# A change to a kernel

A Trainium2 kernel in Tile. Each change is traced through the code before it is run; then its result is given, and at the end why.

## The inputs

From the reference program:

~~~python
D_MODEL = 2048
BATCH = 1
SEQ = 256
DEPTH = 1
N_MIXERS = 3
N_HEADS = 16
HEAD_DIM = D_MODEL // N_HEADS
D_FF = 4 * D_MODEL
CONV_WIDTH = 31
MOBA_BLOCK = 256
MOBA_TOPK = 3
MOBA_Q_CHUNK = 16
FOX_Q_BLOCK = 128
NORM_EPS = 1e-6
NEG_INF = -1e30
LAYER_MIXERS = tuple(i % N_MIXERS for i in range(DEPTH))
N_CONV = LAYER_MIXERS.count(0)
N_MOBA = LAYER_MIXERS.count(1)
N_FOX = LAYER_MIXERS.count(2)
kernel_name = 'hybrid_conv_moba_fox_decoder'
_drawn_inputs = setup_inputs
def setup_inputs(seed: int = 0) -> dict:
    key = jax.random.key(seed)
    ks = iter(jax.random.split(key, 32))
    d = D_MODEL
    sd = d ** -0.5
    return {
        'x': _normal(next(ks), (BATCH, SEQ, d), 1.0),
        'c': _normal(next(ks), (BATCH, d), 1.0),
        'norm1_g': 1.0 + _normal(next(ks), (DEPTH, d), 0.02),
        'norm2_g': 1.0 + _normal(next(ks), (DEPTH, d), 0.02),
        'mod_w': _normal(next(ks), (DEPTH, d, 6 * d), 0.5 * sd),
        'mod_b': _normal(next(ks), (DEPTH, 6 * d), 0.02),
        'mlp_w1': _normal(next(ks), (DEPTH, d, D_FF), sd),
        'mlp_w2': _normal(next(ks), (DEPTH, D_FF, d), D_FF ** -0.5),
        'conv_w_in': _normal(next(ks), (N_CONV, d, 2 * d), sd),
        'conv_b_in': _normal(next(ks), (N_CONV, 2 * d), 0.02),
        'conv_dw_w': _normal(next(ks), (N_CONV, CONV_WIDTH, d), CONV_WIDTH ** -0.5),
        'conv_dw_b': _normal(next(ks), (N_CONV, d), 0.02),
        'conv_ln_g': 1.0 + _normal(next(ks), (N_CONV, d), 0.02),
        'conv_ln_b': _normal(next(ks), (N_CONV, d), 0.02),
        'conv_w_out': _normal(next(ks), (N_CONV, d, d), sd),
        'conv_b_out': _normal(next(ks), (N_CONV, d), 0.02),
        'moba_w_qkv': _normal(next(ks), (N_MOBA, d, 3 * d), sd),
        'moba_q_g': 1.0 + _normal(next(ks), (N_MOBA, HEAD_DIM), 0.02),
        'moba_k_g': 1.0 + _normal(next(ks), (N_MOBA, HEAD_DIM), 0.02),
        'moba_w_o': _normal(next(ks), (N_MOBA, d, d), sd),
        'fox_w_in': _normal(next(ks), (N_FOX, d, 4 * d + N_HEADS), sd),
        'fox_b_f': 2.0 + _normal(next(ks), (N_FOX, N_HEADS), 0.5),
        'fox_q_g': 1.0 + _normal(next(ks), (N_FOX, HEAD_DIM), 0.02),
        'fox_k_g': 1.0 + _normal(next(ks), (N_FOX, HEAD_DIM), 0.02),
        'fox_w_o': _normal(next(ks), (N_FOX, d, d), sd),
    }
def setup_inputs(seed=0):
    import zlib
    import numpy as np
    out = dict(_drawn_inputs(seed))
    spreads = {}
    factors = {'norm1_g': 4.607,
     'norm2_g': 3.335,
     'conv_b_in': 4.783,
     'conv_ln_g': 4.246,
     'conv_ln_b': 4.767,
     'conv_b_out': 2.942,
     'conv_dw_b': 7.004}
    for name, (base, spread) in spreads.items():
        noise = np.random.default_rng([zlib.crc32(name.encode()), seed]).standard_normal(out[name].shape)
        drawn = base * np.exp(spread * noise) if base else spread * noise
        out[name] = jnp.asarray(drawn.astype(out[name].dtype))
    for name, factor in factors.items():
        out[name] = (out[name] * factor).astype(out[name].dtype)
    return out
~~~

## The kernel

This version passes the check below. Parts that the changes do not touch are left out, as marked.

~~~python
from contextlib import ExitStack
from itertools import chain
import concourse.bass as bass
import concourse.tile as tile
from concourse import mybir
from concourse._compat import with_exitstack
F32 = mybir.dt.float32
F32R = mybir.dt.float32r
AF = mybir.ActivationFunctionType
ALU = mybir.AluOpType
PSUM = bass.MemoryType.PSUM
P = 128
T = 256
D = 2048
KT = D // P
FF = 4 * D
QUARTERS = FF // D
# ... lines 18 to 29 left out
SH1, SC1, G1, SH2, SC2, G2 = range(6)
# ... lines 31 to 33 left out
COLS += [w * KT + k for w in (SH2, G2) for k in range(KT)]
RAW = 5
FIRST = 4
PE_TILES = (0, 1, 2, 9, 10, 12, 14, 15)
CONV_AT = {9: (0,), 10: (1,), 11: (2,), 12: (9,), 13: (10,), 14: (12,), 15: (14,)}
ADVANCE = {7: 24, 8: 34, 9: 34, 10: 34, 11: 34, 12: 32, 13: 37, 14: 99}
SHIFT = 2
COPY_AT = {8: 0, 9: 1, 10: 2, 11: 9, 12: 10, 13: 12}
PADDING = 960
UNSHIFTED = 7
LATE_IN = [0] * 8 + [4, 4, 4, 4, 4, 3, 2, 7]
LATE_OUT = [1, 1, 2, 2, 2, 2, 1, 1]
COLS_IN = 4
URGENT = 400
HELD = 8
EARLY_U = 5
UNSCALED = 2
# ... lines 51 to 60 stand in the diff
SUMS = {"R": "C", "Q": "A", "U": "B"}
PLACES = [[(10, (0, 0)), (19, (0, 1)), (28, (0, 2))]]
PLACES += [[(7, (c - 1, 3)), (14, (c, 0)), (21, (c, 1)), (28, (c, 2))] for c in range(1, CHUNKS - 1)]
PLACES[-1] += [(28, (CHUNKS - 2, 3))]
PLACES += [[(0, (CHUNKS - 1, n)) for n in range(4)]]
@with_exitstack
def conv_block(ctx: ExitStack, tc: tile.TileContext, x, vec, dwq, c_row, mod_r, mod_c, w_first, w_in, w_out, w1, w2, out):
    nc = tc.nc
    const = ctx.enter_context(tc.tile_pool(name="const", bufs=1))
    wts = ctx.enter_context(tc.tile_pool(name="wts", bufs=1))
    acts = ctx.enter_context(tc.tile_pool(name="acts", bufs=1))
    scratch = ctx.enter_context(tc.tile_pool(name="scratch", bufs=1, space=bass.MemoryType.DRAM))
    tmp = ctx.enter_context(tc.tile_pool(name="tmp", bufs=2))
    ps = ctx.enter_context(tc.tile_pool(name="ps", bufs=2, space=PSUM))
# ... lines 75 to 83 left out
    def col(name, j=0, n=1):
# ... lines 85 to 95 left out
    nc.gpsimd.memset(ones, 1.0)
    c_silu = const.tile([P, KT], F32, name="c_silu")
    def clear_ends(ub):
        nc.gpsimd.memset(ub[:, 0:PAD], 0.0)
        nc.gpsimd.memset(ub[:, PAD + T :], 0.0)
    for ub in ubufs:
        clear_ends(ub)
    for i in range(2):
        p = ps.tile([P, 2, 2 * T], F32, name="mm", bufs=2)
        for n in range(2):
            at = 8 * i + 4 * n
            nc.tensor.matmul(p[:, n, :], ones[0:1, :], cond[0:1, at : at + 4, :], start=True, stop=True)
        nc.scalar.activation(cond[:, 8 * i : 8 * i + 8, :].rearrange("p k n -> p (k n)"), p.rearrange("p a b -> p (a b)"), AF.Silu)
    cb = cond.rearrange("p k n -> p (k n)")
    nc.scalar.activation(c_silu, col("c", 0, KT), AF.Silu)
    state = {"used": 0}
    modc = const.tile([P, 6 * KT], F32, name="modc")
    for w in (SC1, G1, SC2, G2):
        nc.vector.tensor_scalar(col("modb", w * KT, KT), col("modb", w * KT, KT), 1.0, None, op0=ALU.add)
    amps = {w: const.tile([P, KT], F32, name=f"amp{w}") for w in (SC1, SC2)}
    warm = const.tile([P, 2], F32, name="warm")
    other = warm[:, 1:2]
    def table(func, after):
        nc.scalar.activation(warm[:, 0:1], after, func)
    table(AF.Abs_reciprocal_sqrt, cond[:, KT - 1, 0:1])
    def urgent():
        return tc.high_priority(offset=URGENT)
    HALF = KT // 2
    raw = {}
    parts = {}
    shown = {}
    order = []
    waiting = {"raw": 0, "first": 0, "vec": 0, "x": 0}
    room = {"raw": RAW + 1, "first": FIRST + 1, "vec": 1, "x": 0}
    todo = []
    def source(key):
# ... lines 132 to 134 left out
        if kind == "col":
# ... lines 136 to 142 left out
        if kind == "up":
            return w1[key[1], key[2], key[3]]
        if kind == "down":
# ... lines 146 to 151 left out
    def top_up():
        while todo and waiting[home(todo[0])] < room[home(todo[0])]:
            key = todo.pop(0)
# ... lines 155 to 160 left out
            elif tag == "x":
                raw[key] = x_pool.tile([P, KT, T], F32, name="x1")
            else:
                raw[key] = v2
                with tc.issue_after(state["load"].ins):
                    state["load"] = nc.sync.dma_start(dwq_sb, dwq)
            with tc.issue_after(state["load"].ins) if "load" in state else ExitStack():
                if key in SPLIT_LOADS or key[0] == "down" or key[0] == "up" and key[1:3] not in [(0, n) for n in range(4)]:
                    first_half = nc.sync.dma_start(raw[key][:, 0:HALF], source(key)[:, 0:HALF])
                    with tc.issue_after(first_half.ins):
                        state["load"] = nc.sync.dma_start(raw[key][:, HALF:], source(key)[:, HALF:])
                else:
                    state["load"] = nc.sync.dma_start(raw[key], source(key))
    def take(key):
        assert order[state["used"]] == key, (order[state["used"]], key)
# ... lines 176 to 178 left out
        return raw.pop(key)
    def split_w(key, engine):
        w = take(key)
        if key[:2] == ("up", 0) and key[2] < UNSCALED:
            shown[key] = w
        halves = []
        for h in range(2):
# ... lines 186 to 188 left out
            with tc.issue_after(state["silu"]) if key == ("out", 1, 1) else ExitStack():
                state["w_hi"] = nc.scalar.activation(hi, w[:, ks, :], AF.Copy).ins
            by = nc.vector if key == ("in", HELD, 0) and h == 0 else engine
            with tc.issue_after(state["e_end"]) if key[0] == "out" and engine is nc.vector else ExitStack():
                end = by.tensor_tensor(lo, w[:, ks, :], hi.bitcast(F32), op=ALU.subtract)
            if by is nc.gpsimd:
                state["pool"] = end.ins
            halves.append((hi, lo))
        parts[key] = halves
    def split_act(dst, src, on_act=True):
        if on_act:
            state["hi_end"] = nc.scalar.activation(dst[:, :, 0:T], src, AF.Copy).ins
        else:
            nc.vector.tensor_copy(dst[:, :, 0:T], src)
        state["lo_end"] = nc.vector.tensor_tensor(dst[:, :, T : 2 * T], src, dst[:, :, 0:T].bitcast(F32), op=ALU.subtract).ins
# ... lines 204 to 233 left out
    def turn(k2):
        b = two()
        nc.vector.transpose(b.rearrange("p a t -> p (a t)"), pair_of(xs, k2).rearrange("p a t -> p (a t)"))
        nc.sync.dma_start(turned[2 * k2 : 2 * k2 + 2].rearrange("k p t -> p k t"), b)
    last_on = {}
    def ordered(engine, op):
        with tc.issue_after(last_on[engine]) if engine in last_on else ExitStack():
            last_on[engine] = op().ins
    def on_dve_next(call, *args, **kw):
        ordered("dve", lambda: call(*args, **kw))
    def on_act_next(*args, **kw):
        ordered("act", lambda: nc.scalar.activation(*args, **kw))
    def flip(dst, src):
        on_dve_next(nc.vector.transpose, dst, src)
    def store_blocks(t, b):
        flat = scratch.tile([4, 32, 4, P], F32, name="flat", bufs=4)
        ordered("act", lambda: nc.scalar.dma_start(flat.rearrange("a i g m -> (a i) (g m)"), b))
        return flat
    def load_blocks(w, flat):
        ordered("act", lambda: nc.scalar.dma_start(w.rearrange("p (a m) -> p a m", a=4), flat.rearrange("a i g m -> (i g) a m")))
# ... lines 254 to 259 left out
    def u_high(dst, t, w):
        hi, _, src = views(dst, t, w)
        on_act_next(hi, src, AF.Copy)
    def u_low(dst, t, w):
        hi, lo, src = views(dst, t, w)
        on_dve_next(nc.vector.tensor_tensor, lo, src, hi.bitcast(F32), op=ALU.subtract)
    def new_u(chunk):
        if chunk == CHUNKS - 1:
            return mp.tile([P, 4, 2 * T], F32R, name="s", bufs=5)
        return mp.tile([P, 4, 2 * T], F32R, name="u2", bufs=2)
    def flat_two():
        return two().rearrange("p a t -> p (a t)")
    def combine(a, b):
        a, b = [w.rearrange("p (k n) -> p k n", k=4) for w in (a, b)]
        for part in range(2):
# ... lines 275 to 284 left out
            nc.vector.tensor_tensor(b, a, block(0, 0), op=ALU.add)
# ... lines 286 to 289 left out
            keep("Q", a)
    def quad_key(chunk, s, name):
        q, h = divmod(chunk, 2)
        return ("up", q, 4 * h + "ABPC".index(name), s)
    def left_of(name, k):
        if name in combos:
            return [combos[name][:, k, n : n + P] for n in (0, P)]
        t, kh = {"A": (0, 0), "B": (0, 1), "U": (1, 1), "P": (1, 0)}[name]
        at = HALF * kh + k
        return [hl[at // 2][:, at % 2, n : n + P] for n in (t * P, T + t * P)]
    def down_order(chunk):
        return (0, 1) if chunk == 0 else (1, 0)
    events = []
    for at, places in enumerate(PLACES):
        slots = [("slot", at + 1, name, s, a) for s, name in SLOTS for a in range(2)]
        done = 0
        for upto, (chunk, n) in places:
# ... lines 307 to 318 stand in the diff
            return []
        ev = events[j]
        if ev[0] == "down":
            _, chunk, n, c, a = ev
            return [("down", chunk // 2, 2 * n + chunk % 2, c)] if a == 0 else []
        keys = []
        if ev[4] == 0 and ev[2] in "ABC":
            keys.append(quad_key(ev[1], ev[3], ev[2]))
        return keys
    def needs_sum(j):
        if j < len(events) and events[j][0] == "slot" and events[j][2] in "RU" and events[j][4] == 0:
            return [quad_key(events[j][1], events[j][3], SUMS[events[j][2]])]
        return []
    held_raw = {}
# ... lines 333 to 336 left out
    def script():
# ... lines 338 to 344 left out
        for j, ev in enumerate(events):
            if j + AHEAD < len(events):
                yield fresh(needs(j + AHEAD) + needs_sum(j + AHEAD + 1))
            yield at_event.get(ev, [])
    e_tiles = []
    def load_e(chunk, s):
        key = quad_key(chunk, s, "P")
        for a in range(2):
            ks = slice(a * HALF, (a + 1) * HALF)
            nc.gpsimd.dma_start(e_tiles[s][:, ks], source(key)[:, ks])
        for a in range(2):
            ks = slice(a * HALF, (a + 1) * HALF)
            nc.gpsimd.dma_start(e_tiles[s][:, ks], source(quad_key(chunk, s, "A"))[:, ks], accum_op=ALU.add)
    def weights_of(ev):
        ks = slice(ev[4] * HALF, (ev[4] + 1) * HALF)
        if ev[0] == "down":
            _, chunk, n, c, a = ev
            return raw_of(("down", chunk // 2, 2 * n + chunk % 2, c))[:, ks]
        _, chunk, name, s, a = ev
        if name in "PRU":
            return e_tiles[s][:, ks]
        return raw_of(quad_key(chunk, s, {"Q": "A"}.get(name, name)))[:, ks]
    def add_weights(ev):
        _, chunk, name, s, a = ev
        ks = slice(a * HALF, (a + 1) * HALF)
        total, other_one = e_tiles[s][:, ks], raw_of(quad_key(chunk, s, SUMS[name]))[:, ks]
        if name == "Q":
            on_dve_next(nc.vector.tensor_tensor, other_one, total, other_one, op=ALU.subtract)
        else:
            on_dve_next(nc.vector.tensor_tensor, total, total, other_one, op=ALU.add)
    def prepare(j):
        if j >= len(events):
            return
        ev = events[j]
        with urgent():
            w = weights_of(ev)
            hi = wts.tile([P, HALF, P], F32R, name="hi", bufs=6)
            lo = wts.tile([P, HALF, P], F32R, name="lo", bufs=6)
            on_act_next(hi, w, AF.Copy)
            if j + 1 < len(events) and events[j + 1][0] == "slot" and events[j + 1][2] in SUMS:
# ... lines 385 to 401 stand in the diff
        spare = ps.tile([P, 2, 2 * T], F32, name="mm", bufs=2)
        accs = [ps_two().rearrange("p a t -> p (a t)") for _ in range(2)]
        banks = {"A": whole[:, 0, :], "R": whole[:, 1, :], "P": accs[0], "U": accs[0], "Q": accs[1]}
        banks["B"], banks["C"] = [ps.tile([P, 512], F32, name=name, bufs=1) for name in ("small", "row")]
        sp, sa, s2, s4, b1, b2, b3 = room_two
        tasks = {}
        flats = []
        def at_tick(j, *fns):
            tasks.setdefault(j, []).extend(fns)
        jobs_down = [(chunk, n) for chunk in range(CHUNKS) for n in range(4)]
        def sums_of(job):
            chunk, n = job
            if job == jobs_down[-1]:
                return [(0, slice(0, 512), whole[:, 0, :])] + [(1, slice(h * T, h * T + T), accs[h][:, 0:T]) for h in range(2)]
            at = jobs_down.index(job) - (4 * CHUNKS - 6)
            p = whole if at > 0 and at % 2 else spare
            return [(t, slice(0, 512), p[:, t, :]) for t in range(2)]
        def y_at(n, t, cs):
            return y[:, t, 512 * n + cs.start : 512 * n + cs.stop]
        def preload(job):
            for t, cs, p in sums_of(job):
                on_act_next(p, y_at(job[1], t, cs), AF.Copy)
        def dve(*args, **kw):
            return lambda: on_dve_next(tt, *args, **kw)
        def turn(j, ticks, dst, t, b, w):
            stored, loaded, relu, high, low = ticks
            at_tick(j + stored, lambda: flats.append(store_blocks(t, b)))
            at_tick(j + loaded, lambda: load_blocks(w, flats.pop(0)))
            at_tick(j + relu, lambda: square_relu(w))
            at_tick(j + high, lambda: u_high(dst(), t, w))
            at_tick(j + low, lambda: u_low(dst(), t, w))
        def u_of(chunk, g):
            def tile_of():
                if u2[chunk][g] is None:
                    u2[chunk][g] = new_u(chunk)
                return u2[chunk][g]
            return tile_of
        def after_slot(j, chunk, name):
            def late(usual, at_end):
                return [usual if chunk < CHUNKS - 1 else at_end]
            if name == "U" and chunk < CHUNKS - 1:
                at_tick(j + 1, lambda: load_e(chunk + 1, 1))
            if name == "P":
                at_tick(j + 1, lambda: on_act_next(sp, banks["P"], AF.Copy))
            if name == "A":
# ... lines 447 to 464 stand in the diff
                for kk, w in enumerate(parts.pop(ev)):
                    three(banks[name], left_of(name, 4 * s + 2 * a + kk), w, s == a == kk == 0, s == a == kk == 1)
            state["mm_end"] = state["three_end"]
            if s == a == 1:
                after_slot(j, chunk, name)
            if (name, s, a) == ("U", 0, 1) and chunk < CHUNKS - 1:
                at_tick(j + 1, lambda: load_e(chunk + 1, 0))
        def down(j, ev):
            _, chunk, n, c, a = ev
            job = (chunk, n)
            steps = [(4 * c + 2 * a + kk, w, r) for kk, w in enumerate(parts[ev]) for r in sums_of(job)]
            if job == jobs_down[-1]:
                if (c, a) != (down_order(chunk)[-1], 1):
                    return
                steps = [(4 * c + 2 * a + kk, w, r) for r in sums_of(job)
                         for c in down_order(chunk) for a in range(2) for kk, w in enumerate(parts["down", chunk, n, c, a])]
            with tc.issue_after(state["mm_end"].ins):
                for k, w, (t, cs, p) in steps:
                    m = u2[chunk][k // 4][:, k % 4, :]
                    three(p, [m[:, x : x + P] for x in (t * P, T + t * P)], [x[:, cs] for x in w],
                          chunk == 0 and k == 0, (k // 4, k % 4) == (down_order(chunk)[-1], 3), False)
            state["mm_end"] = state["three_end"]
            if (c, a) == (down_order(chunk)[-1], 1):
                after_down(j, job)
        def after_down(j, job):
            chunk, n = job
            at = jobs_down.index(job)
            if chunk < CHUNKS - 1:
                for t, cs, p in sums_of(job):
                    at_tick(j + 1, lambda t=t, cs=cs, p=p: on_act_next(y_at(n, t, cs), p, AF.Copy))
                ready = [at + 1] if at < 4 * CHUNKS - 6 else [at + 2]
            else:
                j += n == 0
                for t, cs, p in sums_of(job):
                    at_tick(j + 1, lambda t=t, cs=cs, p=p: finish_y(n, t, cs, p))
                ready = [at + 2]
            for nxt in ready:
                if nxt < len(jobs_down) and jobs_down[nxt][0]:
                    at_tick(j + 2, lambda nxt=nxt: preload(jobs_down[nxt]))
        def finish_y(n, t, cs, p):
# ... lines 505 to 513 stand in the diff
        for j, ev in enumerate(events):
            prepare(j + AHEAD)
            with urgent():
                for fn in tasks.pop(j, ()):
                    fn()
                for key in at_event.get(ev, []):
                    ordered("dve", lambda: mod_col(key[1]))
            if ev[0] == "slot":
# ... lines 522 to 538 stand in the diff
                    fn()
    row_ps = []
    pending = []
    def mod_chunk(nb, kg):
        w = take(("mod", nb, kg))
        group = next(g for g in GROUPS if nb in g)
        b = group.index(nb)
        begin, end = b == 0 and kg == 0, b == len(group) - 1 and kg == 3
        if begin:
            mod_finish()
            row_ps.append(ps.tile([P, 512], F32, name="row", bufs=1))
        for k in range(4):
            state["row_end"] = nc.tensor.matmul(
                row_ps[0][32 * k : 32 * k + 32, :], cz[:, 4 * kg + k, 3 - b : 35 - b], w[:, 4 * k : 4 * k + 4, :],
                start=begin, stop=end,
            )
        if end:
            r = tmp.tile([P, 512], F32, name="rowsb", bufs=1)
            with urgent(), tc.issue_after(state["hi_end"]):
                nc.scalar.activation(r, row_ps.pop(), AF.Copy)
            pending.append(([4 * nb for nb in group], 4, r))
    def shift_row(at, w):
        if at == 0:
            row_ps.append(ps.tile([P, 512], F32, name="row", bufs=1))
# ... lines 563 to 568 left out
    def fold_shift():
# ... lines 570 to 572 left out
        with urgent():
            nc.scalar.activation(r[:, 0 : n * P], row_ps.pop()[:, 0 : n * P], AF.Copy)
            for j in range(n):
                nc.tensor.matmul(p[:, j : j + 1], r[:, j * P : (j + 1) * P], col("pick", 0, 1), start=True, stop=True)
            nc.scalar.activation(shc, p[:, 0:n], AF.Copy)
    def mod_bias(at, n, src):
        cs = slice(at, at + n)
        which, k = divmod(at, KT)
        if which in amps:
            g = col("n1g" if which == SC1 else "n2g", k, n)
            nc.vector.tensor_tensor(src, src, col("modb", at, n), op=ALU.add)
            nc.vector.tensor_tensor(amps[which][:, k : k + n], src, g, op=ALU.mult)
        else:
            return nc.vector.tensor_tensor(modc[:, cs], src, col("modb", at, n), op=ALU.add)
    def mod_finish():
        while pending:
            ats, nj, r = pending.pop(0)
            n = len(ats)
            p = ps.tile([P, 512], F32, name="row", bufs=1)
            with urgent():
                for j in range(nj):
                    state["fold_end"] = nc.tensor.matmul(
                        p[:, n * j : n * j + n], r[:, j * P : (j + 1) * P], col("pick", 0, n), start=True, stop=True
                    )
                for b, at in enumerate(ats):
                    with tc.issue_after(state["lo_end"]) if "lo_end" in state else ExitStack():
                        mod_bias(at, nj, p[:, 0 : nj * n].rearrange("p (j n) -> p n j", n=n)[:, b, :])
    def mod_col_halves(at):
        w = take(("col", at))
        which, k = divmod(at, KT)
        accs = [modc[:, at : at + 1], other]
# ... lines 604 to 608 left out
        in_order(lambda: nc.vector.scalar_tensor_tensor(
            accs[0], accs[0], other, col("modb", at), op0=ALU.add, op1=ALU.add
        ))
        if which in amps:
            in_order(lambda: nc.vector.tensor_tensor(amps[which][:, k : k + 1], accs[0], col("n1g", k), op=ALU.mult))
    def mod_col(at):
        w = take(("col", at)).rearrange("p k n -> p (k n)")
        which, k = divmod(at, KT)
        acc = modc[:, at : at + 1]
        if which == SH2 and "cond" in state:
            n = HALF * P
            for half, total in zip(state["cond"], (acc, rest2[:, k : k + 1])):
# ... lines 621 to 623 left out
        with tc.issue_after(state["e_end"]) if "e_end" in state else ExitStack():
            nc.vector.scalar_tensor_tensor(w, w, 1.0, cb, op0=ALU.mult, op1=ALU.mult, accum_out=acc)
        if which in amps:
            return nc.vector.scalar_tensor_tensor(
                amps[which][:, k : k + 1], acc, col("modb", at), col("n1g", k), op0=ALU.add, op1=ALU.mult
# ... lines 629 to 637 left out
    def mcol(which, k):
        return modc[:, which * KT + k : which * KT + k + 1]
    def column_sum(p, tiles, first=True, last=True):
        for i, s in enumerate(tiles):
            nc.tensor.matmul(
                p, ones, s, start=first and i == 0, stop=last and i == len(tiles) - 1
            )
    def inverse_root(ms, src, scale, r, then=None):
# ... lines 646 to 652 left out
        nc.vector.scalar_tensor_tensor(ms, src, EPS / scale, q, op0=ALU.add, op1=ALU.mult)
        nc.vector.scalar_tensor_tensor(r, ms, 3.0 / scale, guess, op0=ALU.subtract, op1=ALU.mult)
        return r
    def rms_factor(total, ms, r, times=1):
        return inverse_root(ms, total, 1.0 / (times * D), r)
# ... lines 658 to 665 left out
    def spread(r):
        return r[:, None, :].to_broadcast([P, 2, T])
# ... lines 668 to 670 left out
        return hl[k2]
    def scaled(k2, r):
        n = two()
        nc.vector.tensor_tensor(n, pair_of(xs, k2), spread(r), op=ALU.mult)
        return n
    def modulate(k2, n, sh, sc, h):
        for c in range(2):
            k = 2 * k2 + c
            nc.scalar.activation(h[:, c, :], n[:, c, :], AF.Identity, scale=amps[sc][:, k : k + 1], bias=mcol(sh, k))
        split_act(new_hl(k2), h)
    def squares(src, s=None):
        s = cp.tile([P, 4, T], F32, name="sq", bufs=1) if s is None else s
        nc.scalar.activation(s, src, AF.Square)
# ... lines 684 to 690 stand in the diff
        return job[0] == "up" and job[2] > 1
    quota = {("in", i): n for i, n in enumerate(LATE_IN)}
    quota.update({("out", i): LATE_OUT[i] for i in range(HALF)})
    after = {}
    for job in jobs:
        n = quota.get(job, 0)
# ... lines 697 to 706 stand in the diff
        return [("first", k) for k in ks]
    for k in range(KT):
        order += by_col(k) + held_w(k)
    order += [jobs[HELD] + (0,), ("vec", 0), jobs[HELD] + (1,)]
    parts_early = [("out", 1, 0)]
    for n, job in enumerate(jobs):
        if n >= HELD and n < len(jobs) - 1:
            order += [jobs[n + 1] + (c,) for c in range(2) if jobs[n + 1] + (c,) not in order]
        if n == len(jobs) - 1:
            plan = script()
            order += chain(*[next(plan) for _ in range(AHEAD)])
        if n == KT - 1:
            order += parts_early
        if job == ("out", 0):
            order += [("x", 0)]
        order += after[job]
    order += chain(*plan)
    def splits(job):
        for c in range(2):
            if job + (c,) in parts_early:
                continue
            on_pool = job[0] == "in" or job in POOLED
            with urgent():
                split_w(job + (c,), nc.gpsimd if on_pool else nc.vector)
    def evac(p, cs=slice(0, 2), out=None):
        t1 = two()[:, cs, :]
        t2 = two()[:, cs, :] if out is None else out
        nc.scalar.activation(t1, p[:, cs, T : 2 * T], AF.Copy)
        nc.vector.tensor_tensor(t2, p[:, cs, 0:T], t1, op=ALU.add)
# ... lines 736 to 759 left out
    for _ in range(2):
        p = ps.tile([P, 2, 2 * T], F32, name="mm", bufs=2)
        held += [pair(p[:, n, :]) for n in range(2)]
    held += [ps.tile([P, 2, T], F32, name="acc", bufs=2) for _ in range(2)]
    held += [pair(ps.tile([P, 512], F32, name=name, bufs=1)) for name in ("small", "row")]
    def in_order(op):
        with tc.issue_after(state["dve"].ins) if "dve" in state else ExitStack():
            state["dve"] = op()
    def first_mm(k, h):
        w = take(("first", k))
        with tc.issue_after(state["step_end"].ins) if k else ExitStack():
# ... lines 771 to 777 left out
    def take_col(at):
        if ("col", at) in SPLIT_LOADS:
# ... lines 780 to 786 left out
    for k in range(KT):
# ... lines 788 to 802 left out
        state["hi_end"] = nc.scalar.activation(hl[k // 2][:, c, 0:T], h, AF.Copy).ins
# ... lines 804 to 821 left out
    def tap_of(ct, j):
        return u[ct][:, j : j + T], col("dww", ct * TAPS + j)
    def tap(out, acc, ct, j):
        s, w = tap_of(ct, j)
        if j == 0:
            nc.vector.tensor_scalar(out, s, w, col("dwb", ct), op0=ALU.mult, op1=ALU.add)
        elif acc is None and ct < UNSHIFTED:
            nc.vector.tensor_scalar(out, s, w, None, op0=ALU.mult)
        elif acc is None:
            nc.vector.scalar_tensor_tensor(out, s, w, state["small"][:, T : 2 * T], op0=ALU.mult, op1=ALU.add)
        else:
            nc.vector.scalar_tensor_tensor(out, s, w, acc, op0=ALU.mult, op1=ALU.add)
    def join(out, acc, s):
        nc.vector.tensor_tensor(out, acc, s, op=ALU.add)
# ... lines 836 to 844 left out
    def stream():
        tail = iter(())
        for ct in on_dve:
            steps = conv_steps(ct)
            for _ in range((TAPS - 1) // 2):
# ... lines 850 to 853 left out
            for _ in tail:
                yield
            tail = steps
        for _ in tail:
            yield
    conv_taps = stream()
    def advance(n):
        for _ in range(n):
# ... lines 862 to 869 left out
    def add_shift(tiles, n):
        by = state["small"][:, None, T : 2 * T].to_broadcast([P, n, T])
        nc.vector.tensor_tensor(tiles, tiles, by, op=ALU.add)
    def sum_round(pairs, first=False, last=()):
        for n, tiles in enumerate(zip(*pairs)):
            for m, t in enumerate(tiles):
                g = 2 * n + m
                state["stats_end"] = nc.tensor.matmul(
                    state["small"][32 * g : 32 * g + 32, 0:T], ones[:, 0:32], t, start=first, stop=m in last,
# ... lines 879 to 883 left out
    def fold_stats(sums):
        st = ps.tile([P, 2, 2 * T], F32, name="mm", bufs=2)
        for n in range(2):
            nc.tensor.matmul(st[:, n, 0:T], col("fold", n * P, P), sums, start=True, stop=False)
        return st
    def add_stats(st, pairs, last):
        for n, (d, q) in enumerate(pairs):
            stop = last and n == len(pairs) - 1
# ... lines 892 to 894 left out
    def copy_wide(ct, both=True):
        wides[ct] = cp.tile([P, 4, T + 28], F32, name="wide", bufs=2)
        for q in range(4):
            for g in range(4):
                dst = wides[ct][32 * q : 32 * q + 32, g, :]
                src = u[ct][32 * g : 32 * g + 32, q : q + T + 28]
                if both and (g % 2 or (q, g) == (3, 2)):
                    state["copied"] = nc.vector.tensor_copy(dst, src).ins
# ... lines 903 to 905 left out
    def make_diag(ct):
        diags[ct] = cp.tile([P, 32, 32], F32, name="diag", bufs=2)
        at = PE_TILES.index(ct)
        with tc.issue_after(state["pool"]):
            nc.gpsimd.tensor_tensor(
                diags[ct],
                col("same", 0, 32)[:, None, :].to_broadcast([P, 32, 32]),
                dwq_sb[:, 32 * at : 32 * at + 32][:, :, None].to_broadcast([P, 32, 32]),
                op=ALU.mult,
            )
    def pe_conv(ct, sq=None):
        wide = wides.pop(ct)
        diag = diags.pop(ct)
        p = ps.tile([P, 2, 2 * T], F32, name="mm", bufs=2)[:, 0, 0:T] if sq is None else ps_two()[:, 0, :]
        if sq is not None:
            nc.tensor.matmul(p, col("ident", 0, P), state["shift"], start=True, stop=False)
# ... lines 922 to 927 left out
        with urgent():
            if ct == 14:
                nc.vector.scalar_tensor_tensor(cv(ct), p, col("dwb", ct), state["shift"], op0=ALU.add, op1=ALU.add)
            elif sq is None:
                nc.scalar.activation(cv(ct), p, AF.Identity, bias=col("dwb", ct))
            else:
                nc.vector.tensor_scalar(cv(ct), p, col("dwb", ct), None, op0=ALU.add)
                nc.scalar.activation(sq, p, AF.Square, bias=col("dwb", ct))
    def gate(i, t2):
        sg = two()[:, 0, :]
        state["sg"] = nc.scalar.activation(sg, t2[:, 1, :], AF.Sigmoid, bias=col("b_in", KT + i))
        u[i] = ubufs[i % len(ubufs)]
        nc.vector.scalar_tensor_tensor(
            u[i][:, PAD : PAD + T], t2[:, 0, :], col("b_in", i), sg, op0=ALU.add, op1=ALU.mult
# ... lines 942 to 947 left out
    with urgent():
        split_w(jobs[HELD] + (0,), nc.gpsimd)
        take(("vec", 0))
        with tc.issue_after(state["w_hi"]):
            gate(0, held[0])
        for i in range(1, 6):
            gate(i, held[i])
        with tc.issue_after(state["sg"].ins):
            split_w(jobs[HELD] + (1,), nc.gpsimd)
        with tc.issue_after(state["w_hi"]):
            gate(6, held[6])
        gate(7, held[7])
    advance(ADVANCE[HELD - 1])
    for n, job in enumerate(jobs):
        if n < HELD:
            continue
        for ct in CONV_AT.get(n, ()) + ((15,) if n == KT - 1 else ()):
            make_diag(ct)
# ... lines 966 to 973 stand in the diff
            with tc.issue_after(state["sg"].ins) if n == HELD else ExitStack():
                copy_wide(COPY_AT[n], False)
        if n == KT - 1:
            for key in parts_early:
                split_w(key, nc.gpsimd)
        kind, i = job[0], job[-1]
        if kind == "out" and i > 0:
            p = ps_two()
        elif not by_tokens(job):
            p = ps.tile([P, 2, 2 * T], F32, name="mm", bufs=2)
        if by_tokens(job) and i == 2:
            sums = ps.tile([P, 2, 2 * T], F32, name="mm", bufs=2)
        plain = kind == "up" and job[1] == 0 and i < UNSCALED
        if job == ("up", 0, 0):
            mm(p, 0, job + (0,), xa, range(SIDE))
            for at in range(2 * UNSCALED):
                shift_row(at, shown.pop(("up", 0, at // 2, at % 2)))
# ... lines 991 to 993 left out
        elif job in K_OUTER:
# ... lines 995 to 997 left out
        elif kind == "in":
            rows = list(after[job]) if i < KT - 1 else []
# ... lines 1000 to 1002 left out
            for c in range(2) if i < KT - 1 else (1, 0):
                for ks in (range(HALF), range(HALF, KT)):
                    mm(p, c, job + (c,), hl, ks, i == KT - 1)
                    with tc.issue_after(state["mm_end"].ins):
# ... lines 1007 to 1015 left out
        if kind == "in":
# ... lines 1017 to 1027 left out
            for ct in CONV_AT.get(n, ()):
                with tc.issue_after(state["mm_end"].ins):
                    mix(ct)
            advance(ADVANCE.get(n, 0))
            if n == KT - 2:
                with tc.issue_after(state["mm_end"].ins):
# ... lines 1034 to 1038 left out
            with tc.issue_after(state["conv_end"].ins):
                stats(2)
            with tc.issue_after(state["stats_end"].ins):
# ... lines 1042 to 1045 left out
            table(AF.Abs_reciprocal_sqrt, sq[:, 2, 0:1])
            sums = two()[:, 0, :]
            rows = after[job][COLS_IN:]
            with urgent(), tc.issue_after(state["conv_end"].ins):
                sum_round([(cv(k), sq[:, k - 12, :]) for k in (12, 13)], last=(1,))
                sum_round([(cv(14), sq[:, 2, :])], last=(0,))
                nc.scalar.activation(sums, state["small"][:, 0:T], AF.Copy)
            with tc.issue_after(state["stats_end"].ins):
                mods(rows[:1])
            with urgent(), tc.issue_after(state["row_end"].ins):
                st = fold_stats(sums)
                add_stats(st, [(cv(15), sq15[:, 1, :])], True)
            conv_pool.__exit__(None, None, None)
            early_scope.__exit__(None, None, None)
# ... lines 1060 to 1065 stand in the diff
            top_up()
            with tc.issue_after(state["sum_end"].ins):
                mods(rows[1:-1])
            nc.vector.tensor_tensor(gb, modc[:, G1 * KT : G1 * KT + KT], col("b_out", 0, KT), op=ALU.mult)
            with urgent():
                mu = cvp.tile([P, T], F32, name="mu")
                mu2 = cvp.tile([P, T], F32, name="mu2")
                factor = ps.tile([P, 512], F32, name="small", bufs=1)
                ms = factor[:, T : 2 * T]
                nc.scalar.activation(mu, st[:, 0, 0:T], AF.Copy, scale=1.0 / D)
                nc.scalar.activation(mu2, st[:, 0, 0:T], AF.Square, scale=1.0 / D)
                nc.vector.scalar_tensor_tensor(ms, st[:, 1, 0:T], 1.0 / D, mu2, op0=ALU.mult, op1=ALU.subtract)
                r = inverse_root(ms, ms, 1.0, factor[:, 0:T], AF.Silu)
            for k2 in range(HALF):
                e = two()
                f = ps_two()
                with urgent():
                    nc.gpsimd.tensor_tensor(e, pair_of(cvs, k2), spread(mu), op=ALU.subtract)
                    state["e_end"] = nc.vector.tensor_tensor(e, e, spread(r), op=ALU.mult).ins
                    for c in range(2):
                        k = 2 * k2 + c
                        with tc.issue_after(state["hi_end"]) if k2 else ExitStack():
                            state["silu"] = nc.scalar.activation(
                                f[:, c, :], e[:, c, :], AF.Silu, bias=col("lnb", k), scale=col("lng", k)
                            ).ins
                    split_act(new_hl(k2), f, k2 % 2 == 0)
            state["e_end"] = state["lo_end"]
            with tc.issue_after(state["row_end"].ins):
# ... lines 1094 to 1098 left out
            mp = ctx.enter_context(tc.tile_pool(name="mlp", bufs=1, side="right"))
            shz = mp.tile([P, KT, 32], F32, name="u2", bufs=2)
            nc.gpsimd.memset(shz, 0.0)
            u2 = [[None] * 2 for _ in range(CHUNKS)]
            combos = {}
            turned = scratch.tile([KT, P, T], F32, name="turned")
            xa = [None] * HALF
            continue
        if kind == "out":
# ... lines 1108 to 1111 left out
            with urgent():
# ... lines 1113 to 1115 left out
                nc.vector.tensor_tensor(xp, t2, xp, op=ALU.add)
            ss = two()
            nc.scalar.activation(ss, xp, AF.Square)
            if i == 0:
                nc.gpsimd.tensor_tensor(sqacc, ss[:, 0, :], ss[:, 1, :], op=ALU.add)
            elif i < HALF - 1:
                for c in range(2):
                    nc.gpsimd.tensor_tensor(sqacc, sqacc, ss[:, c, :], op=ALU.add)
# ... lines 1124 to 1129 left out
            if i % 2 == 0:
                four = mp.tile([P, 4, 2 * T], F32R, name="s", bufs=5)
            xa[i] = four[:, 2 * (i % 2) : 2 * (i % 2) + 2, :]
            split_act(xa[i], a)
            turn(i)
            if i == IN_PSUM[0]:
                state["cond"] = []
                for h in range(2):
                    half = ps.tile([P, 2, 2 * T], F32, name="mm", bufs=2).rearrange("p a b -> p (a b)")
                    nc.scalar.activation(half, cb[:, h * HALF * P : (h + 1) * HALF * P], AF.Copy)
                    state["cond"].append(half)
            if i == IN_PSUM[-1] + 1:
                del state["cond"]
            mods(after[job])
            if i == HALF - 2:
                table(AF.Abs_reciprocal_sqrt, ss[:, 0, 0:1])
            if i == HALF - 1:
                mod_finish()
                cs = slice(SH2 * KT, SH2 * KT + KT)
                nc.vector.tensor_tensor(rest2, rest2, col("modb", SH2 * KT, KT), op=ALU.add)
                nc.vector.tensor_tensor(modc[:, cs], modc[:, cs], rest2, op=ALU.add)
                nc.scalar.activation(shz[:, :, 0], modc[:, SH2 * KT : SH2 * KT + KT], AF.Copy)
# ... lines 1152 to 1155 left out
        elif kind == "up":
# ... lines 1157 to 1164 left out
                    for c in range(2):
                        at = 2 * i + c
                        nc.scalar.activation(t2[:, c, :], t2[:, c, :], AF.Relu, bias=shc[:, at : at + 1])
                    nc.vector.tensor_tensor(a, t2, t2, op=ALU.mult)
                if i == 0:
                    u2[0][0] = new_u(0)
                split_act(u2[0][0][:, 2 * i : 2 * i + 2, :], a)
            elif i == 3:
                u2[0][1] = new_u(0)
                with urgent():
                    for t in range(2):
                        flip(room_two[4 + t], sums[:, t, :])
            mods(after[job])
            if i == 1:
# ... lines 1179 to 1184 stand in the diff
    mlp()
def kernel(x, c, norm1_g, norm2_g, mod_w, mod_b, mlp_w1, mlp_w2, conv_w_in, conv_b_in, conv_dw_w,
           conv_dw_b, conv_ln_g, conv_ln_b, conv_w_out, conv_b_out, **unused):
    import numpy as np
    import concourse.bacc as bacc
    from concourse.bass_utils import run_bass_kernel_spmd
    def cols(a):
        return np.asarray(a).reshape(-1, P).T
    def blocks(w):
        kk, n = w.shape
        return np.ascontiguousarray(w.reshape(kk // D, KT, P, n // P, P).transpose(3, 0, 2, 1, 4))
    dww = np.asarray(conv_dw_w)[0].reshape(TAPS, KT, P).transpose(2, 1, 0).reshape(P, KT * TAPS)
    taps = np.zeros((32, D), np.float32)
    taps[:TAPS] = np.asarray(conv_dw_w)[0]
# ... lines 1199 to 1205 left out
    mod_c = m.T.reshape(6 * KT, P, D)[COLS]
# ... lines 1207 to 1235 left out
    out = nc.dram_tensor("out", (P, 2, D), F32, kind="ExternalOutput").ap()
# ... lines 1237 to 1240 left out
    return np.ascontiguousarray(y.transpose(1, 0, 2).reshape(T, D))[None]
~~~

## The check

Each version is built for the chip and then run in the instruction-level simulator with its race detector on. The run must end, and the outputs must be finite and agree with the reference within bounds. A version can fail by a data race, a semaphore race, a deadlock, NaN or inf, wrong values, a read of memory that it has not written, or a refusal by the build. The simulator fills memory that was never written with NaN and refuses most reads of bytes that still belong to an earlier tile. Tile gives a tile its slot at its first write; tiles of one tag take their slots in the order in which the code first writes them, while other ready work may be reordered; a deadlock over slots is found when the kernel is built.

## Change 1, to the kernel above

~~~diff
--- before.py
+++ after.py
@@ -51,10 +51,9 @@
 K_OUTER = [("out", 0), ("up", 0, 1)]
 SIDE = 14
 SPLIT_LOADS = [("col", SC1 * KT + KT - 1), ("col", SH1 * KT + KT - 1), ("first", KT - 1)]
-POOLED = [("out", i) for i in range(6)] + [("up", 0, 1), ("up", 0, 2)]
+POOLED = [("out", i) for i in range(6)]
 IN_PSUM = range(1, 6)
-LATE_GATE = {("up", 0): [1, 1, 2, 2]}
-GATES_EARLY = 6
+GATES = [3, 3, 3, 3, 2, 2]
 CHUNKS = 8
 AHEAD = 5
 SLOTS = [(0, name) for name in "PRCAQB"] + [(1, "P"), (0, "U")] + [(1, name) for name in "RCAQBU"]
@@ -307,12 +306,10 @@
             events += slots[done:upto] + [("down", chunk, n, c, a) for c in down_order(chunk) for a in range(2)]
             done = upto
     at_event = {}
-    gates_left = [("col", G2 * KT + k) for k in range(GATES_EARLY, KT)]
-    for chunk in range(CHUNKS - 2):
-        at_event["down", chunk, 1, down_order(chunk)[0], 0] = [gates_left.pop(0)]
-    for n in (2, 3):
-        for a in range(2):
-            at_event["down", CHUNKS - 2, n, 1, a] = [gates_left.pop(0)]
+    gates_left = [("col", G2 * KT + k) for k in range(KT)]
+    for places, count in zip(PLACES, GATES):
+        for _, (chunk, n) in places[:count]:
+            at_event["down", chunk, n, down_order(chunk)[0], 0] = [gates_left.pop(0)]
     assert not gates_left
     def needs(j):
         if j >= len(events):
@@ -385,17 +382,17 @@
                 add_weights(events[j + 1])
             on_dve_next(nc.vector.tensor_tensor, lo, w, hi.bitcast(F32), op=ALU.subtract)
             parts[ev] = [[x[:, 4 * kk : 4 * kk + 4, :].rearrange("p k n -> p (k n)") for x in (hi, lo)] for kk in range(2)]
-    def fetch(n):
-        pieces = []
-        for t in range(2):
-            b = room_two[2 * (n % 3) + t]
-            for g in range(4):
-                nc.sync.dma_start(
-                    b[32 * g : 32 * g + 32, :].rearrange("p (a t) -> p a t", t=32),
-                    turned[4 * n : 4 * n + 4, :, 32 * (4 * t + g) : 32 * (4 * t + g) + 32].rearrange("k (a p) t -> p (k a) t", p=32),
-                )
-            pieces.append(b)
-        return pieces
+    residual = {}
+    def fetch():
+        tile_of = mp.tile([P, 4, 512], F32, name="s", bufs=5)
+        for n in range(len(residual) // 2, len(residual) // 2 + 2):
+            for t in range(2):
+                b = residual[n, t] = tile_of[:, 2 * (n % 2) + t, :]
+                for g in range(4):
+                    state["load"] = nc.sync.dma_start(
+                        b[32 * g : 32 * g + 32, :].rearrange("p (a t) -> p a t", t=32),
+                        turned[4 * n : 4 * n + 4, :, 32 * (4 * t + g) : 32 * (4 * t + g) + 32].rearrange("k (a p) t -> p (k a) t", p=32),
+                    )
     def mlp():
         tt = nc.vector.tensor_tensor
         whole = ps.tile([P, 2, 2 * T], F32, name="mm", bufs=2)
@@ -447,18 +444,18 @@
                 at_tick(j + 1, lambda: on_act_next(sa, banks["A"], AF.Copy))
                 at_tick(j + 2, dve(s2, sa, banks["R"], op=ALU.subtract), dve(s4, sp, s2, op=ALU.add))
                 at_tick(j + 3, dve(s4, banks["C"], s4, op=ALU.subtract), lambda: flip(b1, s4))
-                turn(j, (7, 10, *late(18, 12), *late(20, 12), *late(21, 13)), u_of(chunk, 1), 0, b1, b1)
+                turn(j, (*late(7, 4), *late(10, 8), *late(18, 13), *late(20, 13), *late(21, 14)), u_of(chunk, 1), 0, b1, b1)
             if name == "Q":
                 at_tick(j + 1, dve(s2, banks["Q"], s2, op=ALU.add))
                 at_tick(j + 2, lambda: on_dve_next(nc.vector.scalar_tensor_tensor, sp, s2, -1.0, sp, op0=ALU.mult, op1=ALU.subtract),
                         lambda: flip(b2, sp))
-                turn(j, (6, 9, *late(16, 11), *late(19, 11), *late(20, 12)), u_of(chunk, 1), 1, b2, b2)
+                turn(j, (*late(6, 3), *late(9, 7), *late(16, 12), *late(19, 12), *late(20, 13)), u_of(chunk, 1), 1, b2, b2)
             if name == "B":
                 at_tick(j + 1, dve(sa, banks["B"], sa, op=ALU.add), lambda: flip(b3, sa))
-                turn(j, (5, 8, *late(15, 10), *late(18, 10), *late(19, 11)), u_of(chunk, 0), 0, b3, b3)
+                turn(j, (*late(5, 3), *late(8, 6), *late(15, 11), *late(18, 11), *late(19, 12)), u_of(chunk, 0), 0, b3, b3)
             if name == "U":
                 at_tick(j + 1, dve(s2, banks["U"], s2, op=ALU.add), lambda: flip(s4, s2))
-                turn(j, (4, 7, *late(14, 9), *late(17, 9), *late(18, 10)), u_of(chunk, 0), 1, s4, s4)
+                turn(j, (*late(4, 2), *late(7, 5), *late(14, 9), *late(17, 9), *late(18, 10)), u_of(chunk, 0), 1, s4, s4)
         def slot(j, ev):
             _, chunk, name, s, a = ev
             with tc.issue_after(state["mm_end"].ins):
@@ -505,9 +502,8 @@
             s = y_at(n, t, cs)
             at_d = slice(512 * n + cs.start, 512 * n + cs.stop)
             on_dve_next(tt, s, p, cb[:, at_d], op=ALU.mult)
-            on_dve_next(tt, s, s, residual[n][t][:, cs], op=ALU.add)
+            on_dve_next(tt, s, s, residual[n, t][:, cs], op=ALU.add)
             nc.sync.dma_start(out[:, t, at_d], s)
-        residual = {}
         at_tick(events.index(("down", CHUNKS - 2, 2, 1, 0)) + 1, lambda: preload((CHUNKS - 2, 3)))
         for t, w in enumerate((s4, sp)):
             turn(0, (0, 4, 8, 8, 9), u_of(0, 1), t, (b1, b2)[t], w)
@@ -522,17 +518,17 @@
                 slot(j, ev)
             else:
                 down(j, ev)
-            if ev == ("down", CHUNKS - 2, 3, 0, 0):
+            if ev == ("down", CHUNKS - 3, 3, 0, 0):
+                ordered("dve", lambda: nc.vector.transpose(flipped, modc[:, 4 * KT : 6 * KT]))
                 gates = scratch.tile([1, D], F32, name="gates")
+                for g in range(4):
+                    nc.gpsimd.dma_start(
+                        gates[0].rearrange("(k g j) -> g k j", k=KT, g=4)[g], flipped[32 * g + KT : 32 * g + 2 * KT, :]
+                    )
+                nc.gpsimd.dma_start(cb, gates.to_broadcast([P, D]))
+            if ev in (("slot", CHUNKS - 1, "Q", 1, 1), ("down", CHUNKS - 2, 2, 1, 1)):
                 with tc.issue_after(state["load"].ins):
-                    stored = nc.sync.dma_start(gates[0].rearrange("(k p) -> p k", p=P), modc[:, G2 * KT : G2 * KT + KT])
-                with tc.issue_after(stored.ins):
-                    state["load"] = nc.sync.dma_start(cb, gates.to_broadcast([P, D]))
-            if ev[0] == "down" and ev[3:] == (down_order(ev[1])[0], 0):
-                job = ev[1:3]
-                if job[0] == CHUNKS - 1:
-                    with tc.issue_after(state["load"].ins):
-                        residual[job[1]] = fetch(job[1])
+                    fetch()
         with urgent():
             for j in sorted(tasks):
                 for fn in tasks[j]:
@@ -684,7 +680,6 @@
         return s
     late = [("mod", nb, kg) for nb in ROWS for kg in range(4)] + [("col", SH2 * KT + k) for k in range(COLS_IN, KT)]
     cols_in = [("col", SH2 * KT + k) for k in range(COLS_IN)]
-    last = [("col", G2 * KT + k) for k in range(GATES_EARLY)]
     jobs = [("in", i) for i in range(KT)] + [("out", i) for i in range(HALF)]
     jobs += [("up", 0, i) for i in range(4)]
     def by_tokens(job):
@@ -697,10 +692,7 @@
         after[job], late = late[:n], late[n:]
         if job == ("in", KT - 1):
             after[job] = cols_in + after[job]
-        if job[:2] in LATE_GATE:
-            n = LATE_GATE[job[:2]][job[2]]
-            after[job], last = last[:n], last[n:]
-    assert not late and not last
+    assert not late
     def by_col(k):
         return [("col", SC1 * KT + k), ("col", SH1 * KT + k)]
     def held_w(*ks):
@@ -966,8 +958,6 @@
         if n < len(jobs) - 1:
             splits(jobs[n + 1])
         else:
-            for s in range(2):
-                load_e(1, s)
             for j in range(AHEAD):
                 prepare(j)
         if n in COPY_AT:
@@ -1060,6 +1050,7 @@
             x_pool = ctx.enter_context(tc.tile_pool(name="res", bufs=1))
             room["x"] = 1
             shc = x_pool.tile([P, 2 * UNSCALED], F32, name="shc")
+            flipped = x_pool.tile([P, 32], F32, name="flipped")
             gb = x_pool.tile([P, KT], F32, name="gb")
             rest2 = x_pool.tile([P, KT], F32, name="rest2")
             nc.gpsimd.memset(rest2, 0.0)
@@ -1179,6 +1170,8 @@
                 room_two = [flat_two() for _ in range(6)] + [tmp.tile([P, 512], F32, name="rowsb", bufs=1)]
                 combos = {name: mp.tile([P, HALF, 2 * P], F32R, name="s", bufs=5) for name in "RCQ"}
                 e_tiles += [mp.tile([P, KT, P], F32, name="s", bufs=5) for _ in range(2)]
+                for s in range(2):
+                    load_e(1, s)
                 y = xs.rearrange("p k t -> p (k t)").rearrange("p (b f) -> p b f", b=2)
             if i == 2:
                 combine(*room_two[1:3])
~~~

### Trace

1. Hunks in order.
 - `POOLED` drops ("up",0,1) and ("up",0,2). `LATE_GATE` and `GATES_EARLY` give way to `GATES`.
 - `at_event` places all 16 G2 columns inside `mlp`.
 - `fetch` writes two [P,4,512] tiles of tag "s" (5 slots) instead of `room_two`.
 - `turn` ticks of the last chunk change.
 - `finish_y` indexes `residual[n, t]`.
 - Gates go `modc` -> DVE transpose into `flipped` -> DRAM `gates` -> `cb`, on the gpsimd queue. `fetch` moves to two events.
 - `last` goes away; `load_e(1, s)` moves from the last job to ("up",0,1); `flipped` [P,32] is new in `x_pool`.

2. `POOLED`. The two up jobs now split with `nc.vector`; `tensor_tensor` on SBUF operands is legal there. The `e_end` edge applies only to "out" keys. This takes the Pool queue's splits out of the way of the moved `load_e`. Nothing is left waiting on a removed instruction.

3. `GATES`: does every column land once, and before the transpose? 3+3+3+3+2+2 = 16. First trips: PLACES[0] gives (0,0),(0,1),(0,2). Middle: PLACES[3] gives (2,3),(3,0),(3,1). Last: PLACES[5] gives (4,3),(5,0). The transpose stands at ("down",5,3,0,0), in PLACES[6]; chunk 5 uses order (1,0), so that event exists. All 16 `mod_col` calls precede it in code, and `assert not gates_left` holds. `script` yields the same `at_event`, so `take` meets the keys in the same order.

4. Last-chunk ticks, with slot A1 a=1 as tick 0. Then Q ends at 2, B at 4, U at 6; down(6,2) is 7–10, down(6,3) 11–14, down(7,0) 15–18.
 Flips: A 3, Q 4, B 5, U 7. Stores: A 4, Q 5, B 7, U 8. Loads: A 8, Q 9, B 10, U 11, so the `flats` FIFO matches its stores.
 Highs: A 13, Q 14, B 15, U 15; lows 14, 15, 16, 16. Down(7,0) reads `u2[7][1]` from 15 and `u2[7][0]` from 17, and tasks run before the event of their tick. `*late(...)` gives one element each, so five ticks are unpacked.

5. `fetch`. First call: `len(residual)//2` = 0, so n = 0, 1. Second: length 4 gives 2, so n = 2, 3. Planes 2*(n%2)+t are 0–3, each 512 wide, and `turned[4*n : 4*n+4]` keeps its old indexing. All eight keys exist before `finish_y` reads `residual[n, t]`.

6. Can tag "s" deadlock at the end? Before, the five slots hold R, C, Q, e0, e1. `e_tiles[0]` is last used by (7,U,0,1), R by (7,R,1,1), C by (7,C,1,1). Fetch 1 comes after (7,Q,1,1), when those uses precede it. Fetch 2 comes at tick 8, after U1 at 6, when all five old tiles have had their last use. The two u tiles follow at 13 and 15: four new tiles against five slots.
 Fetch 2 also queues behind weight loads on sync. A pending load may need the raw tile taken at `prepare(13)`, freed by `prepare(14)`, called at tick 9. That call comes ahead of the u writes on the ordered ACT chain. No cycle follows.

7. Moved `load_e`. Four xa tiles hold "s" slots, so e0 takes the fifth and e1 needs an xa release. The first-write order becomes e0, e1, then the combos written by `combine` at i == 2. Printed uses of xa are the unscaled up work, for i < UNSCALED = 2, which precedes the new loads. The other up lines are left out. On those printed uses, nothing that frees xa depends on e1.

8. Space: slot size is 4*512*4 = 8192 bytes, same as the other "s" tiles. `flipped` adds 128 bytes per partition; the total cannot be formed.

9. Gate layout. `flipped[32g+c, j]` = `modc[32g+j, 64+c]`. Rows 32g+16..32g+31 are G2, k = 0..15. The destination index is 128k+32g+j, which equals column k, partition 32g+j. Values for `cb` are right. The overwrite of `cb` follows its last `mod_col` reader, and Tile orders the DRAM write and read of `gates`.

10. The transpose's input: `modc[:, 4 * KT : 6 * KT]` is columns 64–95. From `range(6)`, SC2 is 4 and G2 is 5, so columns 64–79 are SC2. Who writes those?
 `modc = const.tile(...)` has no memset after it. `mod_bias` writes `modc[:, cs]` only in its else branch; for `which in amps`, which includes SC2, it writes `src` in place and `amps[which]`. `mod_col` does write `modc[:, at]`, but its amps branch multiplies by "n1g", the SC1 gain, and the printed "col" keys are SC1, SH1, SH2 and G2. The "n2g" gain appears only in `mod_bias`. So SC2 arrives by rows and its `modc` columns stay unwritten.
 The old code read `modc[:, G2 * KT : G2 * KT + KT]` alone and never touched columns 64–79; the other printed readers use SH1, G1, SH2 and G2.

11. Does the unwritten half matter? The simulator fills it with NaN. The transpose reads all 32 columns and, if that read were let through, would put 16 NaN rows per quadrant into `flipped`. The DMAs take only `flipped[32 * g + KT : ...]`, so the result stays finite. The read of never-written bytes nevertheless happens on every schedule, and the check counts such a read as a failure by itself. The Trainium skill does not say how a transpose treats unwritten inputs. The unprinted COLS lines could only help if they also listed SC2, which the "n1g" branch contradicts.

12. Weighing. Slots, ticks, residual indexing and gate layout hold together. The one certain fault is the transpose at ("down",5,3,0,0), which reads SC2 columns 64–79 of `modc` that no printed line writes. The forecast is a read of memory never written; the same event could instead be reported as NaN on the way. A pass remains possible if only consumed values count.

Verdict before the run: it reads memory that it has not written, or goes out of bounds (chance of passing: 27 in 100).

### Result

The version read memory that it had not written, or went out of bounds.

~~~text
RuntimeError: Attempt to read data for sbuf tensor modc_116 (id: 19) accessed memory that's partially uninitialized
~~~

## Trying a fix

Steps 10 and 11 found it: `modc_116` in the message is `modc`, partially uninitialized in the SC2 columns 64–79 that the transpose reads. A repair can write those columns first; clearing them at the tile keeps the 32-column transpose and the new gate path.

~~~diff
--- before.py
+++ after.py
@@ -110,4 +110,5 @@
     state = {"used": 0}
     modc = const.tile([P, 6 * KT], F32, name="modc")
+    nc.gpsimd.memset(modc[:, SC2 * KT : SC2 * KT + KT], 0.0)
     for w in (SC1, G1, SC2, G2):
         nc.vector.tensor_scalar(col("modb", w * KT, KT), col("modb", w * KT, KT), 1.0, None, op0=ALU.add)
~~~

Columns 64–79 hold zeros before the transpose and 80–95 hold the finished G2 columns, so all 32 columns read are written. The zeros end in rows of `flipped` that no DMA takes. No space is added; the memset is one more early Pool instruction, which can move the schedule slightly. The main risk is a fault after the transpose, in the late ticks or in `fetch`, which the first run never reached. Chance of passing: 84 in 100.

The patched version passed the check.

The message names only the tensor `modc`; the pass confirms that its SC2 columns were the fault and that the late ticks and `fetch` run clean; the patched version was not run on a chip. The memset only quiets the check: the same rows of `flipped` are taken and `cb` gets the same values as before. It gives up no part of the change and adds one Pool instruction. A clear of the same columns at another point before the transpose would also write what it reads, but that was not run.

## Why change 1 failed

The deciding rule is the check's: a DVE instruction that reads never-written memory fails, even where the result is dropped. The kernel before the change was protected because its store read `modc[:, G2 * KT : G2 * KT + KT]` alone.

The Trainium skill's Vector page says that the transpose works in independent 32×32 blocks, so on a chip stale SC2 bytes would land only in discarded rows. Only the checker objects.

The trace in hindsight. Step 10 decided it, and step 11 rightly kept the read apart from its discarded result. The cause was the real one.

One statement in step 10 is false: "the other printed readers use SH1, G1, SH2 and G2". SC1 columns of `modc` are read too: `mod_col` and `mod_col_halves` use the column as an input when forming `amps[which]`, and `SPLIT_LOADS` lists an SC1 key. Those readers leave SC2 untouched, so the finding stands.

The recounted ticks, slots, gate placement and 8192-byte tiles agree. Step 7 rested partly on left-out up lines. The pass of the patched version, which adds only the memset, settles for the check the doubts over slots and space in steps 7 and 8; no second fault showed.

To carry over. When a narrow read is widened to fit a block operation such as a 32-column transpose, check that every added column of that tensor has a writer ordered before the read, even if its result is discarded.
